# A change to a kernel

A Trainium2 kernel in raw Bass. Each change is traced through the code before it is run; then its result is given, and at the end why.

## The inputs

From the reference program:

~~~python
D_MODEL = 1024
BATCH = 1
SEQ = 1024
DEPTH = 1
SSM_HEADDIM = 64
SSM_HEADS = 16
SSM_INNER = SSM_HEADS * SSM_HEADDIM
SSM_GROUPS = 2
SSM_HPG = SSM_HEADS // SSM_GROUPS
SSM_STATE = 64
CONV_K = 4
CHUNK = 128
CONV_DIM = SSM_INNER + 2 * SSM_GROUPS * SSM_STATE
ATT_HEADS = 8
ATT_HEADDIM = 128
ATT_INNER = ATT_HEADS * ATT_HEADDIM
Q_BLOCK = 128
N_BRANCHES = 2
EPS = 1e-6
IN_SPLITS = (SSM_INNER, CONV_DIM, SSM_HEADS, ATT_INNER, ATT_INNER, ATT_INNER, ATT_INNER, ATT_HEADS, N_BRANCHES * D_MODEL)
IN_COLS = int(sum(IN_SPLITS))
CHUNK_2 = 64
D_MIX = D_MODEL
HEAD_DIM = 64
ATT_WIDTH = 3 * D_MIX // 8
ATT_HEADS_2 = ATT_WIDTH // HEAD_DIM
ATT_PAST_CHUNKS = 8
ATT_BAND = (ATT_PAST_CHUNKS + 1) * CHUNK_2
REL_CLIP = 128
ML_WIDTH = 3 * D_MIX // 8
ML_HEADS = ML_WIDTH // HEAD_DIM
CONV_WIDTH = 4
GLA_WIDTH = D_MIX - ATT_WIDTH - ML_WIDTH
GLA_HEADS = 4
GLA_DV = GLA_WIDTH // GLA_HEADS
GLA_DK = GLA_DV // 2
GLA_KW = GLA_HEADS * GLA_DK
GLA_RANK = 16
GLA_TAU = 16.0
def setup_inputs(seed=0):
    out = dict(first_inputs(seed))
    for name, value in second_inputs(seed + 1).items():
        if name != "x":
            out[name + "_2"] = value
    return out
def setup_inputs(seed=0):
    import zlib
    import numpy as np
    out = dict(_drawn_inputs(seed))
    spreads = {}
    factors = {'b_ada': 6.868,
     'norm_w': 3.819,
     'conv_b': 8.0,
     'd_skip': 129.427,
     'ssm_norm_w': 5.922,
     'b_gate': 21.34,
     'b_alpha_2': 4.986,
     'rel_bias_2': 8.0,
     'ml_norm_g_2': 3.247}
    for name, (base, spread) in spreads.items():
        noise = np.random.default_rng([zlib.crc32(name.encode()), seed]).standard_normal(out[name].shape)
        drawn = base * np.exp(spread * noise) if base else spread * noise
        out[name] = __import__('jax').numpy.asarray(drawn.astype(out[name].dtype))
    for name, factor in factors.items():
        out[name] = (out[name] * factor).astype(out[name].dtype)
    return out
~~~

## The kernel

This version passes the check below. Parts that the changes do not touch are left out, as marked.

~~~python
from contextlib import ExitStack
import concourse.bass as bass
from concourse import mybir
F32 = mybir.dt.float32
F32R = mybir.dt.float32r
ALU = mybir.AluOpType
ACT = mybir.ActivationFunctionType
AX = mybir.AxisListType
P = 128
T = 1024
D = 1024
KT = D // P
# ... lines 13 to 30 left out
PAIRS = 3
HD = 64
W2 = PAIRS * P
# ... lines 34 to 59 left out
NVEC2 = _count(VEC2, [("norm_g_2", 8), ("conv_w_2", CONV_K * 2 * PAIRS), ("b_alpha_2", 1), ("final_g_2", 8),
                      ("ml_norm_g_2", PAIRS), ("gla_norm_g_2", 2)])
# ... lines 62 to 70 left out
N_MG = N_SMALL2 + 1
N_GG = N_MG + PAIRS
N_BAND = N_GG + 2
N_ML = N_BAND + 4 * PAIRS
N_GLA = N_ML + 4 * PAIRS
N_OUT2 = N_GLA + 4
N_TILES = N_OUT2 + 10
def build(nc, io, out):
    ctx = ExitStack()
    with ctx:
# ... lines 81 to 110 left out
        ha_hi = ha("ha_hi", [P, KT, T], F32R)
        ha_lo = ha("ha_lo", [P, KT, T], F32R)
# ... lines 113 to 183 left out
        def split_hi(act, n, adv=0):
            act.wait_ge(w_loaded[n % 2], 16 * (n // 2 + 1) + 16 * adv)
            if n >= 2:
                act.wait_ge(mm_done, n - 1 + 2 * adv)
            act.activation(w_hi[:, n % 2, :, :], w_raw[:, n % 2, :, :], ACT.Copy).then_inc(hi_done, 1)
        def split_lo(dve, n, adv=0):
            dve.wait_ge(hi_done, n + 1 + 2 * adv)
            dve.tensor_tensor(w_lo[:, n % 2, :, :], w_raw[:, n % 2, :, :],
                              w_hi[:, n % 2, :, :].bitcast(F32), ALU.subtract).then_inc(lo_done, 1)
        def project(pe, n, x_hi, x_lo, adv=0, after=None):
            pe.wait_ge(lo_done, n + 1 + 2 * adv)
            if n >= 2:
                pe.wait_ge(acc_free[n % 2], n // 2 + adv)
            for k in range(KT):
                if after is not None:
                    pe.wait_ge(x_lo_done, after + k + 1)
                passes = [(w_hi, x_hi), (w_hi, x_lo), (w_lo, x_hi)]
                for i, (w, x) in enumerate(passes):
                    for h in range(2):
                        mm = pe.matmul(acc[:, n % 2, h * HALF:(h + 1) * HALF], w[:, n % 2, k, :],
                                       x[:, k, h * HALF:(h + 1) * HALF],
                                       start=(k == 0 and i == 0), stop=(k == KT - 1 and i == 2))
            mm.then_inc(mm_done, 1)
        def project_part(pe, n, part, m, adv=0):
# ... lines 208 to 212 left out
            for k in range(kpart * KT // 2, (kpart + 1) * KT // 2):
                passes = [(w_hi, ha_hi), (w_hi, ha_lo), (w_lo, ha_hi)]
# ... lines 215 to 232 left out
        class Norm:
# ... lines 234 to 236 left out
            def __init__(self, use):
                self.use = use
                self.tiles = use * KT
            def act(self, act, x, sq, root, beside=lambda f: None):
                for f in range(KT):
                    beside(f)
                    if f >= 2:
                        act.wait_ge(self.summed, self.tiles + f - 1)
                    act.activation(sq[:, f % 2, :], x[:, f, :], ACT.Square).then_inc(self.squared, 1)
                self.act_root(act, root)
# ... lines 247 to 257 left out
            def dve(self, dve, root, rstd):
                dve.wait_ge(self.rooted, self.use + 1)
                dve.reciprocal(rstd[:, :], root[:, :])
        class Softplus:
            ready = sem("softplus_u_ready")
            exped = sem("softplus_exped")
            def __init__(self, use):
                self.use = use
            def act(self, act, u, e, relu):
                act.wait_ge(self.ready, self.use + 1)
                act.activation(e, u, ACT.Abs)
                act.activation(relu, u, ACT.Relu)
                act.drain()
                act.activation(e, e, ACT.Exp, scale=-1.0).then_inc(self.exped, 1)
            def dve_ratio(self, dve, e, s, s2):
                dve.wait_ge(self.exped, self.use + 1)
                dve.tensor_scalar(s, e, 2.0, None, ALU.add)
                dve.drain()
                dve.reciprocal(s2, s)
                dve.drain()
                dve.tensor_tensor(s, e, s2, ALU.mult)
                dve.drain()
                dve.tensor_tensor(s2, s, s, ALU.mult)
                dve.drain()
            def dve_series(self, dve, relu, s, s2, p):
                dve.tensor_scalar(p, s2, 1.0 / 15, None, ALU.mult)
                for c in (13, 11, 9, 7, 5, 3):
                    dve.drain()
                    dve.scalar_tensor_tensor(p, p, 1.0 / c, s2, ALU.add, ALU.mult)
                dve.drain()
                dve.scalar_tensor_tensor(p, p, 1.0, s, ALU.add, ALU.mult)
                dve.drain()
                dve.scalar_tensor_tensor(p, p, 2.0, relu, ALU.mult, ALU.add)
# ... lines 291 to 376 left out
        def act_0(act):
# ... lines 378 to 414 left out
            split_hi(act, N_SMALL1)
# ... lines 416 to 418 left out
            for f in range(KT):
                s, b = a1[:, f:f + 1], ada[:, f:f + 1]
                act.activation(ha_hi[:, f, :], xn[:, f, :], ACT.Identity, scale=s, bias=b).then_inc(x_hi_done, 1)
# ... lines 422 to 426 left out
            split_hi(act, N_XBC)
            end_stage(act, 0)
        def pe_0(pe):
# ... lines 430 to 475 left out
            project(pe, N_SMALL1, ha_hi, ha_lo, after=LO_SPLITS[0])
# ... lines 477 to 487 left out
        def dve_0(dve):
# ... lines 489 to 521 left out
            split_lo(dve, N_SMALL1)
# ... lines 523 to 529 left out
            for f in range(KT):
# ... lines 531 to 536 left out
                dve.tensor_tensor(ha_lo[:, f, :], h_tile[:, f % 2, :], ha_hi[:, f, :].bitcast(F32),
                                  ALU.subtract).then_inc(x_lo_done, 1)
                dve.drain()
            split_lo(dve, N_XBC)
# ... lines 541 to 570 left out
        sp1 = {k: ya(f"sp1_{k}", [P, NT * SPR]) for k in ("e", "relu", "s", "s2", "p")}
        sp1_u = Region(ya.at, at_ya + big)("sp1_u", [64, T])
        softplus1 = Softplus(0)
# ... lines 574 to 581 left out
        def act_1(act):
# ... lines 583 to 585 left out
            for t in range(XBC_TILES):
                n, b = N_XBC + t, t % 2
                split_hi(act, n + 1)
# ... lines 589 to 593 left out
                if t == U_TILE:
# ... lines 595 to 597 left out
                    act.activation(sp1["relu"][:, :], u, ACT.Relu)
# ... lines 599 to 604 left out
        def pe_1(pe):
            begin_stage(pe, 1)
            for t in range(XBC_TILES):
                project(pe, N_XBC + t, ha_hi, ha_lo)
                if t == U_TILE:
                    pe.wait_ge(softplus1.ready, 1)
# ... lines 611 to 632 left out
        def dve_1(dve):
# ... lines 634 to 640 left out
            dve.drain().then_inc(softplus1.ready, 1)
            def conv(t):
                n, b = N_XBC + t, t % 2
                split_lo(dve, n + 1)
# ... lines 645 to 662 left out
            for t in range(XBC_TILES):
                conv(t)
                if t == U_TILE:
                    softplus1.dve_ratio(dve, *(sp1[k][:, :] for k in ("e", "s", "s2")))
                if t == U_TILE + 1:
                    softplus1.dve_series(dve, *(sp1[k][:, :] for k in ("relu", "s", "s2", "p")))
# ... lines 669 to 805 left out
        def act_2(act):
# ... lines 807 to 825 left out
            split_hi(act, N_Z + 1)
            exp_decay(0)
            read_tile(0, 0)
            for c in range(NCHUNK):
                act.wait_ge(x_turned, c + 1)
                act.activation(b_tok[:, :], work[:, 2, 0:P], ACT.Copy).then_inc(b_ready, 1)
                split_hi(act, N_Z + 2 * c + 2)
                read_tile(c, 1)
                split_hi(act, N_Z + 2 * c + 3)
# ... lines 835 to 839 left out
        def dve_2(dve):
# ... lines 841 to 894 left out
            split_lo(dve, N_Z + 1)
            for c in range(NCHUNK):
                weights(c)
                split_lo(dve, N_Z + 2 * c + 2)
                outputs(c)
                if c + 1 < NCHUNK:
                    segments(c + 1)
                    split_lo(dve, N_Z + 2 * c + 3)
                finish(c)
            split_lo(dve, N_GATT + 1)
# ... lines 905 to 933 left out
        def pe_3(pe):
            for b in range(2):
                project(pe, N_GATT + b, ha_hi, ha_lo)
            begin_stage(pe, 3)
            for b in range(2, 4):
                project(pe, N_GATT + b, ha_hi, ha_lo)
            project(pe, N_MIX1, ya_hi, ya_lo, after=LO_SPLITS[3])
            end_stage(pe, 3)
        def act_3(act):
            begin_stage(act, 3)
            act.drain().then_inc(ga_saved, 16)
            for j in range(2):
# ... lines 946 to 961 left out
                if j:
                    split_hi(act, N_GATT + 3)
# ... lines 964 to 969 left out
                split_hi(act, N_GATT + 2 + 2 * j)
# ... lines 971 to 976 left out
            split_hi(act, N_MIX1 + 1)
            end_stage(act, 3)
        def dve_3(dve):
            begin_stage(dve, 3)
            dve.drain().then_inc(yz_done, 2)
            for f in range(KT):
                b = f % 2
                if f and b == 0:
                    split_lo(dve, N_GATT + f // 2 + 1)
# ... lines 986 to 999 left out
            split_lo(dve, N_MIX1 + 1)
# ... lines 1001 to 1014 left out
        def pe_4(pe):
# ... lines 1016 to 1021 left out
            with pe.Fori(0, 3) as j:
                for b in range(2):
                    project(pe, N_MIX1 + 1 + b, ya_hi, ya_lo, adv=j)
            project(pe, N_FOX - 1, ya_hi, ya_lo)
            end_stage(pe, 4)
        def act_4(act):
# ... lines 1028 to 1033 left out
            with act.Fori(0, 3) as j:
                for b in range(2):
                    sigmoid(j, b)
                    split_hi(act, N_MIX1 + b + 2, adv=j)
            sigmoid(3, 0)
            split_hi(act, N_FOX)
            sigmoid(3, 1)
            end_stage(act, 4)
        def dve_4(dve):
# ... lines 1043 to 1056 left out
            with dve.Fori(0, 3) as j:
                for b in range(2):
                    mix(j, b)
                    split_lo(dve, N_MIX1 + b + 2, adv=j)
            mix(3, 0)
            split_lo(dve, N_FOX)
# ... lines 1063 to 1143 left out
        def pe_5(pe):
            for i in range(4):
                project(pe, N_FOX + i, ha_hi, ha_lo)
# ... lines 1147 to 1197 left out
        def act_5(act):
            begin_stage(act, 5)
            for i in range(4):
                n = N_FOX + i
                split_hi(act, n + 1)
# ... lines 1203 to 1205 left out
            def head(h, last=False):
# ... lines 1207 to 1222 left out
                for t in range(NT):
                    if t + 1 < NT:
                        exps(t + 1)
                    if t % 2 == 0:
                        split_hi(act, N_FOX + 5 + t // 2, adv=2 * h)
# ... lines 1228 to 1241 left out
        def dve_5(dve):
            begin_stage(dve, 5)
            dve.drain().then_inc(y_gated, 2)
            for i in range(4):
                split_lo(dve, N_FOX + i + 1)
            def head(h):
# ... lines 1248 to 1271 left out
                for t in range(NT):
# ... lines 1273 to 1277 left out
                    if t % 2 == 0:
                        split_lo(dve, N_FOX + 5 + t // 2, adv=2 * h)
# ... lines 1280 to 1299 left out
        def pe_6(pe):
            project(pe, N_MIX2, ya_hi, ya_lo, after=LO_SPLITS[5])
            begin_stage(pe, 6)
            with pe.Fori(0, 3) as j:
                for b in range(2):
                    project(pe, N_MIX2 + 1 + b, ya_hi, ya_lo, adv=j)
            project(pe, N_OUT1 - 1, ya_hi, ya_lo)
            end_stage(pe, 6)
        def act_6(act):
            begin_stage(act, 6)
            with act.Fori(0, 4) as j:
                for b in range(2):
                    split_hi(act, N_MIX2 + b + 1, adv=j)
# ... lines 1313 to 1317 left out
                    act.activation(row(ha_hi, 2 * j + b), row(merged, 2 * j + b), ACT.Copy).then_inc(x_hi_done, 1)
            end_stage(act, 6)
        def dve_6(dve):
            begin_stage(dve, 6)
            dve.drain().then_inc(gate6_used, 2)
            with dve.Fori(0, 4) as j:
                for b in range(2):
                    n = N_MIX2 + b
                    split_lo(dve, n + 1, adv=j)
# ... lines 1327 to 1334 left out
                    dve.tensor_tensor(row(ha_lo, 2 * j + b), row(merged, 2 * j + b), row(ha_hi, 2 * j + b).bitcast(F32),
# ... lines 1336 to 1369 left out
        def project_side(pe, n, h, k, first=True):
# ... lines 1371 to 1373 left out
            passes = [(w_hi, ha_hi), (w_hi, ha_lo), (w_lo, ha_hi)]
# ... lines 1375 to 1381 left out
        def sp_8(sp):
# ... lines 1383 to 1386 left out
            load_w(sp, N_MG, cols(w_in2f, MG))
            sp.wait_ge(res_done, 2 * KT + 2)
            sp.dma_start(res_scr, res[:, :, :]).then_inc(res_saved, 16)
        def pe_7(pe):
# ... lines 1391 to 1405 left out
            for n in (N_SMALL2, N_MG):
# ... lines 1407 to 1413 left out
            for k in range(KT + LAG):
# ... lines 1415 to 1419 left out
                if k >= LAG:
                    mm = project_side(pe, N_MG, 1, k - LAG, first=False)
# ... lines 1422 to 1424 left out
        def act_7(act):
# ... lines 1426 to 1439 left out
            def h2_hi(h, k):
                act.wait_ge(h2_done, KT * h + k + 1)
                act.activation(ha_hi[:, k, side(h)], h2_tile[:, k % 2, 0:HALF], ACT.Copy).then_inc(x_hi_done, 1)
            for i, (h, f) in enumerate(OUT1):
                if N_OUT1 + i + 1 == N_SMALL2:
                    act.wait_ge(w_part, 3 * 16)
                split_hi(act, N_OUT1 + i + 1)
# ... lines 1447 to 1452 left out
            split_hi(act, N_MG)
# ... lines 1454 to 1456 left out
            split_hi(act, N_MG + 1)
            end_stage(act, 7)
            end_stage(act, 8)
        def dve_7(dve):
            begin_stage(dve, 7)
            dve.drain().then_inc(res_done, 2)
            dve.memset(sums7[:, :, :], 0.0)
            dve.tensor_tensor(w_norm2[:, :], vec1[:, VEC1["final_norm_w"][0]:VEC1["final_norm_w"][1]],
                              vec2[:, VEC2["norm_g_2"][0]:VEC2["norm_g_2"][1]], ALU.mult)
            dve.drain().then_inc(squares_added, 1)
            def total(h):
                dve.drain()
                dve.scalar_tensor_tensor(sums7[:, 1, side(h)], sums7[:, 0, side(h)], EPS, sums7[:, 1, side(h)], ALU.mult, ALU.add)
                dve.drain().then_inc(dve_steps, 1)
            def invert(h):
                dve.wait_ge(norm7.rooted, norm7.use + 2 * h + 1)
                dve.reciprocal(rstd89[:, side(h)], root89[:, side(h)])
                dve.drain()
            def h2(h, k):
                dve.scalar_tensor_tensor(h2_tile[:, k % 2, 0:HALF], res[:, k, side(h)], w_norm2[:, k:k + 1], rstd89[:, side(h)],
                                         ALU.mult, ALU.mult).then_inc(h2_done, 1)
            def h2_lo(h, k):
                dve.wait_ge(x_hi_done, SPLITS[8] + KT * h + k + 1)
                dve.tensor_tensor(ha_lo[:, k, side(h)], h2_tile[:, k % 2, 0:HALF], ha_hi[:, k, side(h)].bitcast(F32),
                                  ALU.subtract).then_inc(x_lo_done, 1)
                dve.drain()
            for i, (h, f) in enumerate(OUT1):
                n = N_OUT1 + i
                split_lo(dve, n + 1)
                if h and f == 2:
                    invert(0)
                if h and f in EARLY_H2:
                    for k in EARLY_H2.get(f - 1, []):
                        h2_lo(0, k)
                    for k in EARLY_H2[f]:
                        h2(0, k)
                projected(dve, n)
                dve.wait_ge(xt_loaded[i % 2], 16 * (i // 2) + 16)
                dve.scalar_tensor_tensor(res[:, f, side(h)], acc[:, n % 2, side(h)], ada[:, 16:24][:, f:f + 1],
                                         xt_tile[:, i % 2, 0:HALF], ALU.mult, ALU.add).then_inc(acc_free[n % 2], 1)
                dve.drain().then_inc(res_done, 1)
                if i == 2 * KT - 1:
                    h2_lo(0, KT - 1)
                dve.wait_ge(norm7.squared, norm7.tiles + i + 1)
                dve.tensor_tensor(sums7[:, :, side(h)], sums7[:, :, side(h)], sq7[:, :, 0:HALF], ALU.add).then_inc(squares_added, 1)
                if f == KT - 1:
                    total(h)
            split_lo(dve, N_MG)
            invert(1)
            h2(1, 0)
            for k in range(KT):
                if k + 1 < KT:
                    h2(1, k + 1)
                h2_lo(1, k)
            split_lo(dve, N_MG + 1)
            end_stage(dve, 7)
            end_stage(dve, 8)
        def pool_7(pool):
            begin_stage(pool, 7)
            for i, (h, f) in enumerate(OUT1):
                pool.wait_ge(res_done, i + 1)
                pool.dma_start(xt_tile[:, i % 2, 0:HALF], xt_scr[:, f, side(h)]).then_inc(xt_loaded[i % 2], 16)
            end_stage(pool, 7)
            end_stage(pool, 8)
        b_gla = Region(at_arena, arena_end)("b_gla", [P, NCHUNK, 1 + CHUNK])
        keep = Region(at_arena + (NCHUNK * (1 + CHUNK) * 4 + 31) // 32 * 32, arena_end)
        B_tok = keep("B_tok", [P, NT, 8])
        em_tok = keep("em_tok", [P, NT, 8])
        PAD = 3
        nxt = keep("nxt", [P, 4, T + 8])
        nxt_t = nxt[:, :, PAD:PAD + T]
        at_arena2 = keep.at
        y2 = Region(at_ya + big, at_ya + 2 * big)("y2", [P, KT, T])
        ar = Region(at_arena2, arena_end)
        spa = {k: ar(f"spa_{k}", [P, T]) for k in ("u", "e", "relu", "s", "s2", "p")}
        bias_rows = ar("bias_rows", [P, 3 * P])
        bias_tile = ar("bias_tile", [P, BANDW])
        bias_moved = sem("bias_moved")
        rel_rev = io["rel_bias_2"].rearrange("a h r -> (a h) r")
        ar = Region(at_ya, at_ya + big)
        spm = {k: ar(f"spm_{k}", [32, T]) for k in ("u", "lf", "m", "s")}
        spm_tok = {k: ar(f"spm_tok_{k}", [P, NT * 32]) for k in ("e", "relu", "s", "s2")}
        ga_t = Region(ar.at, at_ya + big)("ga_t", [P, T])
# ... lines 1540 to 1546 stand in the diff
        U_READY, P_READY, M_READY, AB_READY, RSTD8_READY = 1, 2, 3, 4, 5
        def sp_9(sp):
            for j in range(1, PAIRS):
                load_w(sp, N_MG + j, cols(w_in2f, MG + P * j))
            for j in range(2):
                load_w(sp, N_GG + j, cols(w_in2f, GG + P * j))
# ... lines 1553 to 1577 stand in the diff
            split_hi(act, N_BAND)
            act.wait_ge(gates_dve, M_READY)
            act.activation(em9[:, :], m9[:, :], ACT.Exp, scale=-1.0).then_inc(gates_act, 1)
            projected(act, N_GG + 1)
            act.activation(y2[:, 7, :], acc[:, (N_GG + 1) % 2, :], ACT.Silu).then_inc(acc_free[(N_GG + 1) % 2], 1)
            act.wait_ge(gates_pe, GATES_TURNED)
            for dst, bank in ((B_tok, 2), (em_tok, 3)):
                act.activation(dst[:, :, :], work[:, bank, 0:NT * 32].rearrange("p (t h) -> p t h", h=32)[:, :, 0:8], ACT.Copy)
            for i in range(4):
                n = N_BAND + i
                split_hi(act, n + 1)
                projected(act, n)
                act.activation(nxt_t[:, i, :], acc[:, n % 2, :], ACT.Copy).then_inc(acc_free[n % 2], 1)
            act.drain().then_inc(nxt_ready, 4)
# ... lines 1592 to 1603 stand in the diff
            mm.then_inc(gates_pe, 1)
            project(pe, N_MG + 2, ha_hi, ha_lo)
            pe.wait_ge(gates_dve, P_READY)
            for i in range(NT):
                mm = pe.transpose(work[0:32, 2 + i // 4, i % 4 * P:(i % 4 + 1) * P], spm_tok["e"][:, i * 32:(i + 1) * 32],
                                  ident[:, :])
            mm.then_inc(gates_pe, 1)
            project(pe, N_GG, ha_hi, ha_lo)
            project(pe, N_GG + 1, ha_hi, ha_lo)
            pe.wait_ge(gates_dve, AB_READY)
            pe.wait_ge(gates_act, EM_READY)
            for src, bank in ((spm["u"], 2), (em9, 3)):
                for i in range(NT):
                    mm = pe.transpose(work[:, bank, i * 32:(i + 1) * 32], src[:, i * P:(i + 1) * P], ident[0:32, 0:32])
            mm.then_inc(gates_pe, 1)
            for i in range(4):
                project(pe, N_BAND + i, ha_hi, ha_lo)
            end_stage(pe, 9)
        def dve_9(dve):
            begin_stage(dve, 9)
            dve.wait_ge(gates_act, GATES_READ)
# ... lines 1625 to 1640 stand in the diff
            dve.tensor_scalar(lf[:, :], work[0:32, 2:4, :].rearrange("p a b -> p (a b)"), -1.0, None, ALU.mult)
            dve.drain()
            dve.tensor_tensor_scan(f9[:, :], lf[:, :], zero_col[0:32, :].to_broadcast([32, T]), 0.0, ALU.add, ALU.add)
            dve.tensor_tensor_scan(m9[:, :], lf[:, :], ig9[:, :], 0.0, ALU.add, ALU.max).then_inc(gates_dve, 1)
            dve.drain()
# ... lines 1646 to 1653 stand in the diff
            dve.drain()
# ... lines 1655 to 1661 stand in the diff
                    dve.drain().then_inc(gates_dve, 1)
            end_stage(dve, 9)
        def pool_9(pool):
            begin_stage(pool, 9)
            pool.memset(b_gla[:, :, 0:1], 0.0)
            pool.memset(nxt[:, :, 0:PAD], 0.0)
            with pool.Fori(0, ML_HEADS) as h:
                pool.dma_start(bias_rows[:, P - 1:3 * P - 1],
                               rel_rev[bass.ds(h, 1), 0:2 * P].rearrange("a r -> (a r)").partition_broadcast(P)
                               ).then_inc(bias_moved, 16)
                wait_here(pool, bias_moved, 64 * h + 16)
                pool.tensor_copy(bias_rows[:, 0:P - 1], bias_rows[:, P - 1:P].to_broadcast([P, P - 1]))
                pool.tensor_copy(bias_rows[:, 3 * P - 1:3 * P], bias_rows[:, P - 1:P])
                pool.tensor_copy(bias_tile[:, 0:3 * P], bias_rows[:, P - 1:P].to_broadcast([P, 3 * P]))
                pool.drain()
                pool.dma_start(skew_scr.rearrange("(q w) -> q w", w=3 * P), bias_rows[:, :]).then_inc(bias_moved, 16)
                wait_here(pool, bias_moved, 64 * h + 32)
                pool.dma_start(bias_tile[:, 3 * P:BANDW],
                               skew_scr[P - 1:P - 1 + P * (3 * P - 1)].rearrange("(q w) -> q w", w=3 * P - 1)[:, 0:2 * P]
                               ).then_inc(bias_moved, 16)
                wait_here(pool, bias_moved, 64 * h + 48)
                pool.memset(bias_tile[0:HD, BANDW - HD:BANDW], MASKED)
                pool.memset(bias_tile[HD:P, 0:HD], MASKED)
                pool.drain()
                pool.dma_start(bias_scr[bass.ds(h, 1), :, :].rearrange("a q w -> q (a w)"), bias_tile[:, :]
                               ).then_inc(bias_moved, 16)
                wait_here(pool, bias_moved, 64 * h + 64)
            pool.wait_ge(gates_dve, RSTD8_READY)
            pool.dma_start(root8_scr, root8[:, :]).then_inc(sums_saved, 16)
            pool.wait_ge(gates_dve, AB_READY)
            pool.dma_start(ml_a_scr, spm["s"][0:8, :]).then_inc(sums_saved, 16)
            pool.wait_ge(sums_saved, 64)
            end_stage(pool, 9)
        ar = Region(at_arena2, arena_end)
        bq = ar("bq", [P, T])
        bk = ar("bk", [P, T])
        bv_tok = ar("bv_tok", [P, NT, P])
        band_max = ar("band_max", [P, 2 * NT])
        band_sum = ar("band_sum", [P, 2 * NT])
        band_inv = ar("band_inv", [P, 2 * NT])
        ar = Region(at_ya, at_ya + big)
        band_bias = ar("band_bias", [P, 2, BANDW])
        band_p = ar("band_p", [P, 4, BANDW])
        band_pt = ar("band_pt", [P, 2, BAND_TILES, P])
        att_tok = ar("att_tok", [P, 2 * NT, HD])
        BU = 2 * NT
        FILLS = FILLS2 + 4 * FOX_HEADS
        bias_loaded, band_gated = sem("bias_loaded"), sem("band_gated")
        V5, U5 = FOX_HEADS, FOX_HEADS * NT
        C5 = FOX_HEADS * FC
        N5 = 4 * (FOX_HEADS + 1)
        tok_done, feat_turned = sem("tok_done"), sem("feat_turned")
        HD_SCALE = float(HD) ** -0.5
        def band_tiles(u):
            return min(u // 2, BAND_TILES - 1) + 1
        def band_chunks(u):
            first = sum(1 if band_tiles(v) <= 4 else 2 for v in range(u))
            n = band_tiles(u)
            return [(first, 0, n)] if n <= 4 else [(first, 0, 3), (first + 1, 3, n)]
        def pair_chunks(m):
            first = band_chunks(2 * m)[0][0]
            spans = [(a, b) for _, a, b in band_chunks(2 * m)]
            return [[(first + 2 * i + r, 2 * m + r, a, b) for r in range(2)] for i, (a, b) in enumerate(spans)]
        BC = band_chunks(BU)[0][0]
        def sp_10(sp):
            for i, off in enumerate((AQ, AK, AV, AG)):
                load_w(sp, N_BAND + i, cols(w_in2f, off))
            with sp.Fori(0, PAIRS - 1) as p:
                for i, off in enumerate((AQ, AK, AV, AG)):
                    load_w(sp, N_BAND + 4 + i, cols(w_in2f, off + P + P * p), adv=2 * p)
        def pool_10(pool):
            begin_stage(pool, 10)
            with pool.Fori(0, PAIRS) as p:
                wait_here(pool, band_gated, p + 1)
                pool.dma_start(band_bias[:, :, :], bias_scr[bass.ds(2 * p, 2), :, :].rearrange("h q w -> q h w")
                               ).then_inc(bias_loaded, 16)
            end_stage(pool, 10)
        def pe_10(pe):
            begin_stage(pe, 10)
            with pe.Fori(0, PAIRS) as p:
                def fill(q):
                    project_part(pe, N_BAND + 4 + q // 4, q % 4, FILLS + 4 * p + q // 4, adv=2 * p)
# ... lines 1744 to 1795 left out
        def act_10(act):
            begin_stage(act, 10)
            with act.Fori(0, PAIRS) as p:
# ... lines 1799 to 1803 left out
                def read_next(h):
                    i, half = divmod(h, 2)
                    read_half(act, N_BAND + 4 + i, half, FILLS + 4 * p + i, nxt_t[:, i, :], adv=2 * p)
# ... lines 1807 to 1811 left out
                for u in range(BU):
                    if u % 4 == 1:
                        split_hi(act, N_BAND + 5 + u // 4, adv=2 * p)
# ... lines 1815 to 1823 left out
        def dve_10(dve):
            begin_stage(dve, 10)
            dve.drain().then_inc(band_gated, 1)
            with dve.Fori(0, PAIRS) as p:
# ... lines 1828 to 1832 left out
                for m in range(NT):
# ... lines 1834 to 1846 left out
                    if m % 2 == 1:
                        split_lo(dve, N_BAND + 5 + m // 2, adv=2 * p)
# ... lines 1849 to 1885 left out
        V10, U10, C10, FILLS10 = V5 + PAIRS, U5 + PAIRS * BU, C5 + PAIRS * BC, FILLS + PAIRS * 4
# ... lines 1887 to 1907 left out
        def sp_11(sp):
            for i, off in enumerate((MQ, MK, MV, MO)):
                load_w(sp, N_ML + i, cols(w_in2f, off))
            with sp.Fori(0, PAIRS - 1) as p:
                for i, off in enumerate((MQ, MK, MV, MO)):
                    load_w(sp, N_ML + 4 + i, cols(w_in2f, off + P + P * p), adv=2 * p)
        def pool_11(pool):
# ... lines 1915 to 1917 left out
            with pool.Fori(0, PAIRS) as p:
# ... lines 1919 to 1930 left out
        def pe_11(pe):
            begin_stage(pe, 11)
            with pe.Fori(0, PAIRS) as p:
# ... lines 1934 to 1951 left out
                pe.wait_ge(nxt_ready, N5 + 4 * (PAIRS + 1) + 4 * p)
# ... lines 1953 to 1977 left out
                pe.wait_ge(tok_done, PAIRS + p + 1)
# ... lines 1979 to 1982 left out
        def act_11(act):
            begin_stage(act, 11)
            with act.Fori(0, PAIRS) as p:
# ... lines 1986 to 1994 left out
                split_hi(act, N_ML + 5, adv=2 * p)
# ... lines 1996 to 2006 left out
                split_hi(act, N_ML + 6, adv=2 * p)
# ... lines 2008 to 2011 left out
                split_hi(act, N_ML + 7, adv=2 * p)
# ... lines 2013 to 2017 left out
                split_hi(act, N_ML + 8, adv=2 * p)
# ... lines 2019 to 2023 left out
            for a in range(2):
                act.drain().then_inc(acc_free[a], 4 * PAIRS)
            end_stage(act, 11)
        def dve_11(dve):
            begin_stage(dve, 11)
            dve.drain().then_inc(ml_gated, 1)
            with dve.Fori(0, PAIRS) as p:
                dve.wait_ge(nxt_ready, N5 + 4 * (PAIRS + 1) + 4 * p)
                for i in range(2):
                    conv_taps(dve, ml_conv[:, i, :], lambda k: nxt[:, i, k:k + T],
                              lambda k: vec2[:, VEC2["conv_w_2"][0] + 2 * PAIRS * k + PAIRS * i:][:, bass.ds(p, 1)]
                              ).then_inc(ml_conved, 1)
                    if i == 0:
                        split_lo(dve, N_ML + 5, adv=2 * p)
                for jb in range(NT):
# ... lines 2039 to 2045 left out
                    if jb in (0, 1, 4):
                        split_lo(dve, N_ML + 6 + (0, 1, 4).index(jb), adv=2 * p)
# ... lines 2048 to 2070 left out
                dve.wait_ge(feat_turned, PAIRS + p + 1)
# ... lines 2072 to 2112 left out
        V11 = V10 + PAIRS
        b_now = b_gla[:, :, 1:1 + CHUNK]
        b_ref = b_gla[:, :, 0:CHUNK].rearrange("p c (s t) -> p c s t", t=SUB)[:, :, :, 0:1]
        NXT_READY = N5 + 4 * (2 * PAIRS + 1)
        FILLS11 = FILLS10 + 4 * PAIRS
# ... lines 2118 to 2170 left out
        def pe_12(pe):
# ... lines 2172 to 2237 left out
            for i in range(2):
                pe.wait_ge(tok_done, 2 * PAIRS + 1 + i)
# ... lines 2240 to 2244 left out
        def act_12(act):
# ... lines 2246 to 2288 left out
            act.wait_ge(ss_ready, PAIRS + 1)
            act.activation(root12[:, :], ss12[:, :], ACT.Sqrt, bias=eps_col[:, :], scale=1.0 / GLA_DV).then_inc(root_ready, 1)
            split_hi(act, N_TAIL)
# ... lines 2292 to 2294 left out
            split_hi(act, N_TAIL + 1)
            end_stage(act, 12)
        y2_ready = sem("y2_ready")
        def dve_12(dve):
# ... lines 2299 to 2392 left out
            dve.wait_ge(root_ready, PAIRS + 1)
# ... lines 2394 to 2400 left out
            def gate(i):
                dve.wait_ge(feat_turned, 2 * PAIRS + 1 + i)
# ... lines 2403 to 2409 left out
            split_lo(dve, N_TAIL)
# ... lines 2411 to 2414 left out
            split_lo(dve, N_TAIL + 1)
# ... lines 2416 to 2424 left out
        TURNED12, ROOTED12, HALVES12, PARTS12 = 2 * PAIRS + 2, PAIRS + 1, FILLS11 + KT, 2 * KT
# ... lines 2426 to 2590 left out
~~~

## The check

Each version is built for the chip and then run in the instruction-level simulator with its race detector on. The run must end, and the outputs must be finite and agree with the reference within bounds. A version can fail by a data race, a semaphore race, a deadlock, NaN or inf, wrong values, a read of memory that it has not written, or a refusal by the build. The simulator fills memory that was never written with NaN and refuses most reads of bytes that still belong to an earlier tile. The race detector takes semaphore waits and drains, with what follows from them, as order. Queue order serves between TensorE's matmuls and transposes, except in the row-tile case below; on another engine it does not order a compute instruction's write after an earlier compute instruction's read, whatever the distance. It also counts as data races, when nothing orders them, two engines on one PSUM bank and 32-partition quadrant, reads included; two matmuls from different row tiles of one tiling mode into one bank and quadrant; and two Pool instructions in which different Q7 cores both read or both write the same 16 partitions, the cores being counted from each operand's start partition. A wait on an engine's compute instruction covers its earlier compute instructions. Most reads of SBUF or PSUM bytes last written under another tensor's name are refused, padding included.

## Change 1, to the kernel above

~~~diff
--- before.py
+++ after.py
@@ -1540,7 +1540,7 @@
         ig9 = ar("ig9", [32, T])
         f9 = ar("f9", [32, T])
         m9, em9 = spm["m"], spm["lf"]
-        softplus_al, softplus_ml = Softplus(1), Softplus(2)
+        softplus_ml, softplus_al = Softplus(1), Softplus(2)
         gates_act, gates_pe, gates_dve = sem("gates_act"), sem("gates_pe"), sem("gates_dve")
         GATES_READ, EM_READY = 1, 2
         ALPHA_MUL, U_TURNED, P_TURNED, GATES_TURNED = 1, 2, 3, 4
@@ -1553,25 +1553,24 @@
         def act_9(act):
             begin_stage(act, 9)
             def silu_gate(n, i):
-                if n > N_MG + 1:
-                    split_hi(act, n + 1)
                 projected(act, n)
                 act.activation(y2[:, i, :], acc[:, n % 2, :], ACT.Silu).then_inc(acc_free[n % 2], 1)
             act.wait_ge(res_saved, 16)
             act.activation(ig9[:, :], acc[0:32, N_SMALL2 % 2, :], ACT.Identity, bias=gate_bias2[0:32, :])
             act.activation(ga_t[64:64 + GLA_RANK, :], acc[64:64 + GLA_RANK, N_SMALL2 % 2, :], ACT.Copy)
             act.drain().then_inc(gates_act, 1)
-            softplus_al.act(act, spa["u"][:, :], spa["e"][:, :], spa["relu"][:, :])
             silu_gate(N_MG, 3)
             split_hi(act, N_MG + 2)
+            split_hi(act, N_GG)
             act.wait_ge(gates_pe, U_TURNED)
             u = work[:, 2, 0:NT * 32]
             act.activation(spm_tok["e"][:, :], u, ACT.Abs)
             act.activation(spm_tok["relu"][:, :], u, ACT.Relu)
             act.drain()
             act.activation(spm_tok["e"][:, :], spm_tok["e"][:, :], ACT.Exp, scale=-1.0).then_inc(softplus_ml.exped, 1)
-            for j in range(1, PAIRS):
-                silu_gate(N_MG + j, 3 + j)
+            silu_gate(N_MG + 1, 4)
+            softplus_al.act(act, spa["u"][:, :], spa["e"][:, :], spa["relu"][:, :])
+            silu_gate(N_MG + 2, 5)
             split_hi(act, N_GG + 1)
             projected(act, N_GG)
             act.activation(y2[:, 6, :], acc[:, N_GG % 2, :], ACT.Silu).then_inc(acc_free[N_GG % 2], 1)
@@ -1592,12 +1591,12 @@
             end_stage(act, 9)
         def pe_9(pe):
             begin_stage(pe, 9)
+            project(pe, N_MG + 1, ha_hi, ha_lo)
             pe.wait_ge(gates_act, GATES_READ)
             for h in range(2):
                 mm = pe.matmul(work[:, h, :], w_alpha[64:64 + GLA_RANK, :],
                                ga_t[64:64 + GLA_RANK, h * HALF:(h + 1) * HALF], start=True, stop=True)
             mm.then_inc(gates_pe, 1)
-            project(pe, N_MG + 1, ha_hi, ha_lo)
             pe.wait_ge(gates_dve, U_READY)
             for i in range(NT):
                 mm = pe.transpose(work[:, 2, i * 32:(i + 1) * 32], spm["u"][:, i * P:(i + 1) * P], ident[0:32, 0:32])
@@ -1625,16 +1624,16 @@
             dve.tensor_scalar(spm["u"][:, :], acc[32:64, N_SMALL2 % 2, :], gate_bias2[32:64, :], -1.0, ALU.add,
                               ALU.mult).then_inc(acc_free[N_SMALL2 % 2], 1)
             dve.drain().then_inc(gates_dve, 1)
+            split_lo(dve, N_MG + 2)
             dve.wait_ge(gates_pe, ALPHA_MUL)
             dve.tensor_scalar(spa["u"][:, :], work[:, 0:2, :].rearrange("p a b -> p (a b)"),
                               vec2[:, VEC2["b_alpha_2"][0]:VEC2["b_alpha_2"][1]], -1.0, ALU.add, ALU.mult)
             dve.drain().then_inc(softplus_al.ready, 1)
-            split_lo(dve, N_MG + 2)
-            softplus_al.dve_ratio(dve, *(spa[k][:, :] for k in ("e", "s", "s2")))
             split_lo(dve, N_GG)
             softplus_ml.dve_ratio(dve, *(spm_tok[k][:, :] for k in ("e", "s", "s2")))
             softplus_ml.dve_series(dve, *(spm_tok[k][:, :] for k in ("relu", "s", "s2", "e")))
             dve.drain().then_inc(gates_dve, 1)
+            softplus_al.dve_ratio(dve, *(spa[k][:, :] for k in ("e", "s", "s2")))
             split_lo(dve, N_GG + 1)
             dve.wait_ge(gates_pe, P_TURNED)
             lf = spm["lf"]
@@ -1646,8 +1645,9 @@
             dve.tensor_tensor(spm["u"][:, :], ig9[:, :], f9[:, :], ALU.subtract)
             dve.tensor_tensor(spm["s"][:, :], f9[:, :], m9[:, :], ALU.subtract)
             dve.drain().then_inc(gates_dve, 1)
+            split_lo(dve, N_BAND)
             softplus_al.dve_series(dve, *(spa[k][:, :] for k in ("relu", "s", "s2", "p")))
-            split_lo(dve, N_BAND)
+            split_lo(dve, N_BAND + 1)
             dve.drain()
             la = spa["u"]
             dve.tensor_scalar(la[:, :], spa["p"][:, :], -1.0 / GLA_TAU, None, ALU.mult)
@@ -1655,7 +1655,7 @@
             for c in range(NCHUNK):
                 dve.tensor_tensor_scan(b_gla[:, c, 1:1 + CHUNK], la[:, c * CHUNK:(c + 1) * CHUNK],
                                        zero_col[:, :].to_broadcast([P, CHUNK]), 0.0, ALU.add, ALU.add)
-            for i in range(4):
+            for i in range(1, 4):
                 split_lo(dve, N_BAND + i + 1)
                 if i == 1:
                     dve.reciprocal(root8[:, :], root8[:, :])
~~~

### Trace

1. Hunks in order.
   - H1: `softplus_ml, softplus_al = Softplus(1), Softplus(2)` swaps the use numbers on semaphores `ready` and `exped`.
   - H2 (`act_9`): the weight split inside `silu_gate` goes. `split_hi(act, N_GG)` moves ahead of the `U_TURNED` wait. `softplus_al.act` moves from before gate 3 to between gates 4 and 5. Touches `w_hi`, `acc`, `y2`, `spa`, `exped`.
   - H3 (`pe_9`): `project(N_MG + 1)` moves before the alpha matmul.
   - H4 (`dve_9`): `split_lo(N_MG + 2)` moves before the `ALPHA_MUL` wait, and al's `dve_ratio` moves after the ml series.
   - H5: `split_lo(N_BAND)` moves before al's series and `split_lo(N_BAND + 1)` comes after it.
   - H6: the last loop becomes `range(1, 4)`.

2. Weight split order. The ACT order is now N_MG+2, N_GG (= N_MG+3), N_GG+1, N_BAND, then N_BAND+1 to +4: each once, ascending. DVE: N_MG+2, N_GG, N_GG+1, N_BAND, N_BAND+1, then i=1..3 gives +2, +3, +4. i=0 formerly gave +1, so nothing is lost, and `i == 1` still occurs for `root8`. The counts agree.

3. Does the early `split_hi(act, N_GG)` overwrite `w_hi` in use? It waits `mm_done` >= N_GG-1 = N_MG+2, the count after `project(N_MG + 1)`, the last user of that slot. Could that wait block? The project needs `lo_done` >= N_MG+2, supplied by `split_lo(dve, N_MG + 1)` in `dve_7`. It also needs `acc_free` of the N_SMALL2 bank, which DVE gives when it writes `spm["u"]`, after `GATES_READ`. ACT posts that before gate 3. No cycle forms.

4. Does the moved project overwrite the N_SMALL2 bank before ACT reads it? ACT's two reads precede `act.drain().then_inc(gates_act, 1)`. DVE waits on it, reads partitions 32:64 and only then frees the bank. That chain orders the PE write.

5. `gates_pe`: the alpha matmul gives 1 and the U transposes give 2. P and the final turn give 3 and 4, as the constants say. `gates_dve`: the drain after `spm["u"]` gives 1, the ml series 2, the m9 scan 3, the AB drain 4, the loop 5. Those numbers are unchanged.

6. `exped`. `Softplus.ready` and `Softplus.exped` are class attributes, shared by every use. Use 0 leaves `exped` at 1. ACT now executes ml's inline Exp first, giving 2. `softplus_ml.dve_ratio` waits use+1 = 2, which is met. al's Exp would give 3, and its ratio waits 3. The swap suits this semaphore.

7. `ready`. Who increments it for ml? ml never calls `.act`: ACT waits `gates_pe` for `U_TURNED` and runs Abs, Relu and Exp inline. In `dve_9`, fully printed between the text and the diff, the sole increment is `dve.drain().then_inc(softplus_al.ready, 1)`. The other printed increment is stage 1's `then_inc(softplus1.ready, 1)`. After al's input is written, `ready` is therefore 2.
   `softplus_al.act` executes `act.wait_ge(self.ready, self.use + 1)`. Formerly use 1 asked for 2; now use 2 asks for 3.

8. Could an omitted line raise `ready` once more beforehand? With a prior count of 2, the old wait for 2 would have held before DVE wrote `spa["u"]`. No other wait at the head of the old `act_9` covers that write, so the old version would have raced. The passing version thus fixes the prior count at 1. A later stage cannot help either, because ACT, DVE and PE are held in stage 9 as the next step shows.

9. Following the stop. ACT completes gates 3 and 4 and ml's Exp, then stands at `ready` >= 3 with the value at 2. DVE splits N_GG, finishes ml ratio and series, posts P_READY, then stands in al's `dve_ratio` at `exped` >= 3 with the value at 2. PE projects N_MG+2, turns P, and projects N_GG on the bank gate 4 freed. For `project(N_GG + 1)` it needs `lo_done`, whose split lies behind DVE's wait. Pool reaches `gates_dve` >= RSTD8_READY and stays there. Nobody can issue the missing increment.

10. Does another fault come sooner? Up to that point `spa["u"]` is written after `ALPHA_MUL`. The matmul writes `work` banks 0 and 1 before its increment, and the U transposes use bank 2 under `gates_pe`. `spm_tok` is ordered by `exped` 2. None of these fails.

11. The forecast is a stop in stage 9: ACT waits for a third `ready` increment while only two exist, on every schedule. It should show as a deadlock, ahead of any output comparison.

Verdict before the run: it deadlocks (chance of passing: 3 in 100).

### Result

The version deadlocked.

~~~text
DeadlockException: Deadlock detected!
simulate(): machine quiescent with 8 timeline(s) still parked — deadlock:
  The program has branches, so an instruction said to be still to come may never run.
  Core 0: ACT is stuck at I-1877 (Activation, kernel.py:268): softplus_u_ready (Sem116) is 2 and must be >= 3. Everything found on this core that adds to it has run; DVE I-9816 (Drain, just before kernel.py:191) is the last in program order.
  Core 0: SP is stuck at I-618 (EventSemaphore, just before kernel.py:183): lo_done (Sem104) is 104 and must be >= 105. DVE I-9856 (TensorTensor, kernel.py:191) would add 1, but comes 8 instructions after I-9847, where DVE is stuck; 22 more instructions would add to it.
  Core 0: PE is stuck at I-6535 (EventSemaphore, just before kernel.py:203): lo_done (Sem104) is 104 and must be >= 105. DVE I-9856 (TensorTensor, kernel.py:191) would add 1, but comes 8 instructions after I-9847, where DVE is stuck; 22 more instructions would add to it.
  Core 0: DVE is stuck at I-9847 (TensorScalarPtr, kernel.py:274): softplus_exped (Sem117) is 2 and must be >= 3. ACT I-1880 (Activation, kernel.py:271) would add 1, but comes 4 instructions after I-1877, where ACT is stuck.
  Core 0: PL is stuck at I-11020 (DMACopy, kernel.py:1690): gates_dve (Sem211) is 2 and must be >= 5. DVE I-9861 (TensorScalarPtr, kernel.py:1643) would add 1, but comes 12 instructions after I-9847, where DVE is stuck; 2 more instructions would add to it.
~~~

## Trying a fix

Steps 7 and 9 found this: ACT's softplus_u_ready is 2 against 3, which holds DVE at softplus_exped 2 against 3. One raise must supply ml's unused ready turn. Raising it by 2 in the drain after spa["u"] keeps both swapped orders and releases ACT only after that write.

~~~diff
--- before.py
+++ after.py
@@ -1629,5 +1629,5 @@
             dve.tensor_scalar(spa["u"][:, :], work[:, 0:2, :].rearrange("p a b -> p (a b)"),
                               vec2[:, VEC2["b_alpha_2"][0]:VEC2["b_alpha_2"][1]], -1.0, ALU.add, ALU.mult)
-            dve.drain().then_inc(softplus_al.ready, 1)
+            dve.drain().then_inc(softplus_al.ready, 2)
             split_lo(dve, N_GG)
             softplus_ml.dve_ratio(dve, *(spm_tok[k][:, :] for k in ("e", "s", "s2")))
~~~

The drain takes ready from 1 to 3, so ACT runs al's Exp, exped reaches 3 and DVE goes on. AB_READY is posted before split_lo(dve, N_BAND + 1), so the final turn does not block that split. The wait at exped 3 also covers ACT's reads of spa["u"] before la overwrites it. The remaining risks are a left-out line that counts ready later, or a race in the reordered stage that the deadlock hid; neither looks likely. Chance of passing: 88 in 100.

The patched version passed the check.

The pass confirms that the one missing increment of `ready`, 2 against 3, was the stop and that no second fault lay behind it in the check; the patched version was not run on a chip. The patch cures the fault: ACT still waits for the drain after `spa["u"]`. One drain now raises `ready` for two uses; the raise for ml only fills its turn, since ml's input is signalled by other semaphores, as before the change. No other printed place needs mending.

## Why change 1 failed

The rule comes from the code: a wait for `self.use + 1` on a shared count can be met only if the count is also raised once for each lower-numbered use, by that use or in its stead. The ml use runs its ACT steps inline and has its input signalled through `gates_dve` to PE and `gates_pe` to ACT, so it skips `ready`. Before the change al was use 1 and ml use 2, so the skipped turn was the last one and no wait counted on it.

A chip would hang too, since no engine can issue the third increment; the Trainium skill's "Debugging Trainium Hangs" lists unsatisfiable semaphore waits among the causes.

The trace in hindsight. The forecast of a deadlock was right. Step 7 decided it, and step 9 followed the same stop through ACT, DVE, PE and Pool; SP's wait on `lo_done` was not listed there. Step 8 inferred the prior count of 1 from the passing version because lines are left out; the reported value of `ready` settles it. Steps 2 to 5, on split order, the moved project and the counts, match the code, and the patched version passes with all of them in place.

To carry over. When uses of a helper share one cumulative semaphore and their use numbers are swapped, count the increments and waits of each shared semaphore separately, since a use done inline may raise one of them and skip the other.
